# HGRN2 scan: level scores computed as 64×64 blocks into one PSUM tile, with matching evacuation into the score matrix

A Trainium2 kernel in Tile, reviewed for correctness before it was run.

## The reference

~~~python
import math
import jax, jax.numpy as jnp
from jax import lax
import numpy as np
D_MODEL = 1024
BATCH = 1
SEQ = 512
DEPTH = 2
DEC_BATCH = 1
DEC_SEQ = 256
PAST_LEN = 128
N_MIXERS = 3
D_FF = 2816
NORM_EPS = 1e-6
HG_HEADS = 8
HG_KDIM = D_MODEL // HG_HEADS
HG_VDIM = D_MODEL // HG_HEADS
HG_CHUNK = 64
SW_HEADS = 16
SW_KV_HEADS = 4
SW_HEAD_DIM = D_MODEL // SW_HEADS
SW_WINDOW = 128
SW_BLOCK = 128
ROPE_THETA = 500000.0
ROPE_DIMS = SW_HEAD_DIM // 4
GRID_W = 64
NA_HEADS = 16
NA_HEAD_DIM = D_MODEL // NA_HEADS
NA_MAX_ROWS = 8
NA_COLS = 16
NA_QCOLS = 16
NA_KSPAN = NA_QCOLS + NA_COLS
N_LAYERS_A = len(range(0, DEPTH, N_MIXERS))
N_LAYERS_B = len(range(1, DEPTH, N_MIXERS))
N_LAYERS_C = len(range(2, DEPTH, N_MIXERS))
kernel_name = "hybrid_hgrn2_swa_natten_macaron_encoder"
F32 = jnp.float32
def rmsnorm(x, g):
    xf = x.astype(F32)
    y = xf * lax.rsqrt(jnp.mean(xf * xf, axis=-1, keepdims=True) + NORM_EPS)
    return (y * g.astype(F32)).astype(x.dtype)
def swiglu_ffn(x, w1, w2):
    gate, up = jnp.split(x @ w1, 2, axis=-1)
    return (jax.nn.silu(gate) * up) @ w2
def gla_chunk_scan(q, k, v, logf):
    B, T, H, K = q.shape
    V = v.shape[-1]
    C = HG_CHUNK
    N = T // C
    def to_chunks(a):
        return jnp.moveaxis(a.reshape(B, N, C, H, a.shape[-1]), 1, 0)
    qc, kc, vc, fc = to_chunks(q), to_chunks(k), to_chunks(v), to_chunks(logf)
    incl = jnp.asarray(np.tril(np.ones((C, C), dtype=bool)))
    def step(S, inp):
        qi, ki, vi, fi = inp
        qf, kf, vf = qi.astype(F32), ki.astype(F32), vi.astype(F32)
        b = jnp.cumsum(fi.astype(F32), axis=1)
        o_inter = jnp.einsum('bchk,bhkv->bchv', qf * jnp.exp(b), S)
        rel = b[:, :, None] - b[:, None, :]
        rel = jnp.where(incl[None, :, :, None, None], rel, -jnp.inf)
        A = jnp.einsum('bthk,btshk,bshk->bhts', qf, jnp.exp(rel), kf)
        o_intra = jnp.einsum('bhts,bshv->bthv', A, vf)
        b_end = b[:, -1]
        k_dec = kf * jnp.exp(b_end[:, None] - b)
        S_new = jnp.exp(b_end)[..., None] * S + jnp.einsum('bchk,bchv->bhkv', k_dec, vf)
        return S_new, (o_inter + o_intra).astype(v.dtype)
    S0 = jnp.zeros((B, H, K, V), F32)
    _, o = lax.scan(step, S0, (qc, kc, vc, fc))
    return jnp.moveaxis(o, 0, 1).reshape(B, T, H, V)
def hgrn2_mixer(x, w_in, w_o, g_norm, lb):
    B, T, _ = x.shape
    H, K, V = HG_HEADS, HG_KDIM, HG_VDIM
    q, i, g, f_fw, f_bw = jnp.split(x @ w_in, 5, axis=-1)
    q = q.reshape(B, T, H, K)
    i = i.reshape(B, T, H, V)
    def gates(fpre, lbd):
        lbd = lbd.astype(F32)
        f = lbd + (1.0 - lbd) * jax.nn.sigmoid(fpre.astype(F32))
        logf = jnp.log(f).reshape(B, T, H, K)
        k = (1.0 - f).reshape(B, T, H, K).astype(x.dtype)
        return k, logf
    k_f, logf_f = gates(f_fw, lb[0])
    k_b, logf_b = gates(f_bw, lb[1])
    o_fwd = gla_chunk_scan(q, k_f, i, logf_f)
    rev = lambda a: jnp.flip(a, axis=1)
    o_bwd = rev(gla_chunk_scan(rev(q), rev(k_b), rev(i), rev(logf_b)))
    o = (o_fwd + o_bwd).astype(F32)
    o = o * lax.rsqrt(jnp.mean(o * o, axis=-1, keepdims=True) + NORM_EPS)
    o = o * g_norm.astype(F32).reshape(H, V)
    o = o.reshape(B, T, H * V).astype(x.dtype) * jax.nn.silu(g)
    return o @ w_o
def rope_partial(x):
    T = x.shape[1]
    half = ROPE_DIMS // 2
    inv = jnp.exp(-jnp.arange(half, dtype=F32) * (2.0 / ROPE_DIMS) * math.log(ROPE_THETA))
    ang = jnp.arange(T, dtype=F32)[:, None] * inv[None, :]
    cos = jnp.cos(ang)[None, :, None, :]
    sin = jnp.sin(ang)[None, :, None, :]
    xr = x[..., :ROPE_DIMS].astype(F32)
    x1, x2 = xr[..., :half], xr[..., half:]
    rot = jnp.concatenate([x1 * cos - x2 * sin, x2 * cos + x1 * sin], axis=-1)
    return jnp.concatenate([rot.astype(x.dtype), x[..., ROPE_DIMS:]], axis=-1)
def window_gqa_mixer(x, w_qkv, w_o, sinks):
    B, T, _ = x.shape
    Hq, Hk, d = SW_HEADS, SW_KV_HEADS, SW_HEAD_DIM
    G = Hq // Hk
    L = SW_BLOCK
    nb = T // L
    q, k, v = jnp.split(x @ w_qkv, [Hq * d, Hq * d + Hk * d], axis=-1)
    q = rope_partial(q.reshape(B, T, Hq, d))
    k = rope_partial(k.reshape(B, T, Hk, d))
    v = v.reshape(B, T, Hk, d)
    pad = ((0, 0), (L, L), (0, 0), (0, 0))
    kb = jnp.pad(k, pad).reshape(B, nb + 2, L, Hk, d)
    vb = jnp.pad(v, pad).reshape(B, nb + 2, L, Hk, d)
    kband = jnp.concatenate([kb[:, :-2], kb[:, 1:-1], kb[:, 2:]], axis=2)
    vband = jnp.concatenate([vb[:, :-2], vb[:, 1:-1], vb[:, 2:]], axis=2)
    qb = q.reshape(B, nb, L, Hk, G, d)
    s = jnp.einsum('bnqhgd,bnkhd->bnhgqk', qb, kband).astype(F32) * (d ** -0.5)
    qpos = np.arange(nb)[:, None, None] * L + np.arange(L)[None, :, None]
    kpos = (np.arange(nb)[:, None, None] - 1) * L + np.arange(3 * L)[None, None, :]
    mask = (np.abs(kpos - qpos) <= SW_WINDOW) & (kpos >= 0) & (kpos < T)
    s = jnp.where(jnp.asarray(mask)[None, :, None, None], s, -jnp.inf)
    sink = sinks.astype(F32).reshape(Hk, G)[None, None, :, :, None, None]
    m = jnp.maximum(jnp.max(s, axis=-1, keepdims=True), sink)
    p = jnp.exp(s - m)
    denom = jnp.sum(p, axis=-1, keepdims=True) + jnp.exp(sink - m)
    o = jnp.einsum('bnhgqk,bnkhd->bnqhgd', (p / denom).astype(v.dtype), vband)
    return o.reshape(B, T, Hq * d) @ w_o
def neighbourhood_mixer(x, w_qkv, w_o, rpb):
    B, T, _ = x.shape
    H, d = NA_HEADS, NA_HEAD_DIM
    rows = T // GRID_W
    kr = min(NA_MAX_ROWS, rows)
    q, k, v = jnp.split(x @ w_qkv, 3, axis=-1)
    qg = q.reshape(B, rows, GRID_W, H, d)
    kg = k.reshape(B, rows, GRID_W, H, d)
    vg = v.reshape(B, rows, GRID_W, H, d)
    nqb = GRID_W // NA_QCOLS
    col_start = np.clip(np.arange(nqb) * NA_QCOLS - NA_COLS // 2, 0, GRID_W - NA_KSPAN)
    col_idx = col_start[:, None] + np.arange(NA_KSPAN)[None, :]
    qcol = np.arange(nqb)[:, None] * NA_QCOLS + np.arange(NA_QCOLS)[None, :]
    cs = np.clip(qcol - NA_COLS // 2, 0, GRID_W - NA_COLS)
    kcol = col_idx[:, None, :]
    col_valid = (kcol >= cs[..., None]) & (kcol < cs[..., None] + NA_COLS)
    dc = np.clip(kcol - qcol[..., None], -(NA_COLS - 1), NA_COLS - 1) + NA_COLS - 1
    bias_c = rpb.astype(F32)[:, :, dc]
    bias_c = jnp.where(jnp.asarray(col_valid)[None, None], bias_c, -jnp.inf)
    scale = d ** -0.5
    def row_block(r):
        rs = jnp.clip(r - kr // 2, 0, rows - kr)
        k_rows = lax.dynamic_slice_in_dim(kg, rs, kr, axis=1)
        v_rows = lax.dynamic_slice_in_dim(vg, rs, kr, axis=1)
        k_blk = k_rows[:, :, col_idx]
        v_blk = v_rows[:, :, col_idx]
        q_row = lax.dynamic_index_in_dim(qg, r, axis=1, keepdims=False)
        q_row = q_row.reshape(B, nqb, NA_QCOLS, H, d)
        s = jnp.einsum('bjqhd,bajchd->bhjqac', q_row, k_blk).astype(F32) * scale
        dr = rs + jnp.arange(kr) - r + NA_MAX_ROWS - 1
        bias = jnp.transpose(bias_c[:, dr], (0, 2, 3, 1, 4))
        s = s + bias[None]
        shp = s.shape
        p = jax.nn.softmax(s.reshape(shp[:4] + (kr * NA_KSPAN,)), axis=-1).reshape(shp)
        o = jnp.einsum('bhjqac,bajchd->bjqhd', p.astype(v.dtype), v_blk)
        return o.reshape(B, GRID_W, H * d)
    o = lax.map(row_block, jnp.arange(rows))
    o = jnp.moveaxis(o, 0, 1).reshape(B, T, H * d)
    return o @ w_o
def run_trunk(x, norm_g, final_norm_g, ffn_w1, ffn_w2, hg_w_in, hg_w_o, hg_g_norm, lb_all,
              sw_w_qkv, sw_w_o, sw_sinks, na_w_qkv, na_w_o, na_rpb):
    ia = ib = ic = 0
    for li in range(DEPTH):
        x = x + 0.5 * swiglu_ffn(rmsnorm(x, norm_g[li, 0]), ffn_w1[li, 0], ffn_w2[li, 0])
        h = rmsnorm(x, norm_g[li, 1])
        kind = li % N_MIXERS
        if kind == 0:
            mix = hgrn2_mixer(h, hg_w_in[ia], hg_w_o[ia], hg_g_norm[ia], lb_all[:, li])
            ia += 1
        elif kind == 1:
            mix = window_gqa_mixer(h, sw_w_qkv[ib], sw_w_o[ib], sw_sinks[ib])
            ib += 1
        else:
            mix = neighbourhood_mixer(h, na_w_qkv[ic], na_w_o[ic], na_rpb[ic])
            ic += 1
        x = x + mix
        x = x + 0.5 * swiglu_ffn(rmsnorm(x, norm_g[li, 2]), ffn_w1[li, 1], ffn_w2[li, 1])
    return rmsnorm(x, final_norm_g)
def setup_inputs(seed: int = 0) -> dict:
    key = jax.random.key(seed)
    ks = jax.random.split(key, 20)
    D = D_MODEL
    nrm = lambda k, shape, s: jax.random.normal(k, shape, F32) * s
    return {
        "x_prompt": nrm(ks[0], (BATCH, SEQ, D), 1.0),
        "x_sample": nrm(ks[1], (DEC_BATCH, DEC_SEQ, D), 1.0),
        "norm_g": 1.0 + nrm(ks[2], (DEPTH, 3, D), 0.02),
        "final_norm_g": 1.0 + nrm(ks[3], (D,), 0.02),
        "ffn_w1": nrm(ks[4], (DEPTH, 2, D, 2 * D_FF), D ** -0.5),
        "ffn_w2": nrm(ks[5], (DEPTH, 2, D_FF, D), D_FF ** -0.5),
        "hg_w_in": nrm(ks[6], (N_LAYERS_A, D, 5 * D), D ** -0.5),
        "hg_w_o": nrm(ks[7], (N_LAYERS_A, HG_HEADS * HG_VDIM, D), (HG_HEADS * HG_VDIM) ** -0.5),
        "hg_g_norm": 1.0 + nrm(ks[8], (N_LAYERS_A, HG_HEADS * HG_VDIM), 0.02),
        "hg_lb": nrm(ks[9], (2, DEPTH, HG_HEADS * HG_KDIM), 0.5),
        "sw_w_qkv": nrm(ks[10], (N_LAYERS_B, D, (SW_HEADS + 2 * SW_KV_HEADS) * SW_HEAD_DIM), D ** -0.5),
        "sw_w_o": nrm(ks[11], (N_LAYERS_B, SW_HEADS * SW_HEAD_DIM, D), (SW_HEADS * SW_HEAD_DIM) ** -0.5),
        "sw_sinks": nrm(ks[12], (N_LAYERS_B, SW_HEADS), 0.5),
        "na_w_qkv": nrm(ks[13], (N_LAYERS_C, D, 3 * NA_HEADS * NA_HEAD_DIM), D ** -0.5),
        "na_w_o": nrm(ks[14], (N_LAYERS_C, NA_HEADS * NA_HEAD_DIM, D), (NA_HEADS * NA_HEAD_DIM) ** -0.5),
        "na_rpb": nrm(ks[15], (N_LAYERS_C, NA_HEADS, 2 * NA_MAX_ROWS - 1, 2 * NA_COLS - 1), 0.1),
    }
def reference(x_prompt, x_sample, norm_g, final_norm_g, ffn_w1, ffn_w2, hg_w_in, hg_w_o,
              hg_g_norm, hg_lb, sw_w_qkv, sw_w_o, sw_sinks, na_w_qkv, na_w_o, na_rpb):
    lb_sm = jax.nn.softmax(hg_lb.astype(F32), axis=1)
    lb_all = jnp.cumsum(lb_sm, axis=1) - lb_sm[:, :1]
    y_prompt = run_trunk(x_prompt, norm_g, final_norm_g, ffn_w1, ffn_w2, hg_w_in, hg_w_o,
                         hg_g_norm, lb_all, sw_w_qkv, sw_w_o, sw_sinks, na_w_qkv, na_w_o, na_rpb)
    y_sample = run_trunk(x_sample, norm_g, final_norm_g, ffn_w1, ffn_w2, hg_w_in, hg_w_o,
                         hg_g_norm, lb_all, sw_w_qkv, sw_w_o, sw_sinks, na_w_qkv, na_w_o, na_rpb)
    return (y_prompt, y_sample)
_drawn_inputs = setup_inputs
def setup_inputs(seed=0):
    import zlib
    import numpy as np
    out = dict(_drawn_inputs(seed))
    spreads = {}
    factors = {'final_norm_g': 27.012,
     'hg_g_norm': 50.97,
     'sw_sinks': 200.0,
     'sw_w_qkv': 5.433,
     'sw_w_o': 5.441}
    for name, (base, spread) in spreads.items():
        noise = np.random.default_rng([zlib.crc32(name.encode()), seed]).standard_normal(out[name].shape)
        drawn = base * np.exp(spread * noise) if base else spread * noise
        out[name] = __import__('jax').numpy.asarray(drawn.astype(out[name].dtype))
    for name, factor in factors.items():
        out[name] = (out[name] * factor).astype(out[name].dtype)
    return out
~~~

## The kernel before

This version passed the check below.

Parts that the change does not touch are left out, as marked.

~~~python
import itertools
import math
from contextlib import ExitStack, nullcontext
import concourse.bass as bass
import concourse.tile as tile
from concourse import mybir
from concourse._compat import with_exitstack
F32 = mybir.dt.float32
F32R = mybir.dt.float32r
U8 = mybir.dt.uint8
AF = mybir.ActivationFunctionType
ALU = mybir.AluOpType
AX = mybir.AxisListType
P = 128
D = 1024
DFF = 2816
NC = D // P
NF = DFF // P
TA, TB = 512, 256
T = TA + TB
NBLK = T // P
EPS = 1e-6
HEADS = 8
LEVELS = 7
KV = 4
GQ = 4
HD = 64
RD = 16
NEG = -3.0e38
SEQS = ((0, TA), (TA, TB))
H = T // 2
HB = H // P
PLAIN = 2
GROUPS = (NF - PLAIN) // 4
WBUFS = 8
RAWBUFS = 4
SLOTS = 21
RING = 1024
UP = ("p1", "p7", "p2", "p5", "p4", "p6", "p3")
DOWN = ("p1", "p2", "p5", "p4", "p7", "p6", "p3")
FACTOR = {"p1": "b00", "p2": "b10", "p3": "b11", "p4": "t4", "p5": "t1", "p6": "t2", "p7": "t3"}
class Trunk:
    def __init__(self, ctx, tc, consts):
        self.tc, self.nc = tc, tc.nc
        pool = lambda name, **kw: ctx.enter_context(tc.tile_pool(name=name, bufs=1, **kw))
# ... lines 46 to 60 left out
    def ps(self, n=512):
        t = self.pp.tile([P, 512], F32, tag="ps", name=self.name("ps"), bufs=8)
        return t[:, :n]
    def tmp(self, n, dt=F32):
        tag, bufs, size = ("tA", 8, TA) if n > TB else ("tB", 2, TB)
        t = self.tp.tile([P, size], dt, tag=tag, name=self.name(tag), bufs=bufs)
        return t[:, :n]
    def big(self, shape, dt=F32):
        return self.ap.tile(shape, dt, tag="big", name=self.name("big"), bufs=SLOTS)
    def stat(self, n, bufs=16):
        t = self.sp.tile([P, 8], F32, tag="stat", name=self.name("stat"), bufs=bufs)
        return t[:, :n]
    def xt(self):
        return self.xp.tile([P, D], F32, tag="x", name=self.name("x"), bufs=NBLK)
    def pairs(self, tiles):
        return [[(t[:, 0, lo : lo + n], t[:, 1, lo : lo + n]) for t in tiles] for lo, n in SEQS]
    def setup(self, consts):
# ... lines 78 to 80 left out
        self.eps = cp.tile([P, 1], F32, name="eps")
# ... lines 82 to 86 left out
        self.identr = cp.tile([P, P], F32R, name="ident_r")
# ... lines 88 to 97 left out
        self.cols = cp.tile([P, n], F32, name="cols")
        nc.vector.tensor_copy(self.cols, pt)
    def load_tables(self):
        nc, cp = self.nc, self.cp
        sinks = self.consts[5]
        self.nsinks = cp.tile([P, KV * GQ], F32, name="nsinks")
# ... lines 104 to 121 left out
    def load_next(self):
        key, srcs, shape, how = self.queue.pop(0)
        raws = []
        for src in srcs:
            t = self.wp.tile([P, 1024], F32, tag="wr", name=self.name("wr"), bufs=RAWBUFS)
# ... lines 127 to 136 left out
    def wtile(self):
        return self.wp.tile([P, 1024], F32R, tag="w", name=self.name("w"), bufs=WBUFS)
# ... lines 139 to 146 left out
    def quad_steps(self, key, raws, srcs, order):
# ... lines 148 to 157 left out
        for i, src in enumerate(three):
            t = self.wp.tile([P, 512], F32, tag="s3", name=self.name("s3"), bufs=2)
# ... lines 160 to 163 left out
        def split(name, srcs, eng=None):
# ... lines 165 to 175 left out
            self.staged[(*key, name)] = (view(hi), view(lo), 1 if up else 2)
        own = {"p1": [a11], "p2": [a12], "p3": [a12], "p4": [a22], "p5": [a21], "p6": [a11], "p7": s3}
        second = lambda: nc.vector.tensor_add(a11, a11, a21)
        fourth = lambda: nc.vector.tensor_add(a12, a12, a11)
        after = {"p1": second, "p2": fourth} if up else {"p7": second, "p6": fourth}
        def step(name):
            split(name, own[name], nc.gpsimd if up and name == "p5" else None)
            if name in after:
                after[name]()
        return [(1 if up else 2, lambda name=name: step(name)) for name in order]
    def stage_next(self):
        if not self.loaded:
# ... lines 188 to 196 left out
    def take(self, key):
        while key not in self.staged:
            self.stage_next()
        return self.staged[key][:2]
    def done(self, key):
        self.held -= self.staged.pop(key)[2]
        self.ahead()
    def ahead(self):
        while self.queue or self.loaded:
            if not self.loaded:
                self.load_next()
            if self.held + self.loaded[0][1][0][0] > WBUFS:
                return
            self.stage_next()
    def later(self, *steps):
# ... lines 212 to 215 left out
    def mm3(self, out, a, b, first, last):
        nc = self.nc
        nc.tensor.matmul(out, a[0], b[0], start=first, stop=False)
        nc.tensor.matmul(out, a[0], b[1], start=False, stop=False)
        nc.tensor.matmul(out, a[1], b[0], start=False, stop=last)
    def split(self, src, hi, lo):
        self.nc.scalar.copy(hi, src)
        self.nc.vector.tensor_sub(lo, src, hi.bitcast(F32))
    def load_x(self, srcs):
        nc = self.nc
        self.x = [None] * NBLK
        last = None
        blocks = [srcs[s][lo : lo + P, :] for s, (_, n) in enumerate(SEQS) for lo in range(0, n, P)]
        for b, src in enumerate(blocks):
            self.x[b] = self.xt()
            with self.tc.issue_after(last) if last else nullcontext():
                last = nc.sync.dma_start(self.x[b], src).ins
            if b == HB - 1:
# ... lines 234 to 238 left out
        for b in range(HB):
            with self.tc.issue_after(order) if order else nullcontext():
                order = self.norm_block(b)
        self.turn(0, 0, 0)
# ... lines 243 to 247 left out
        def rest():
            for b in range(HB, NBLK):
                self.norm_block(b)
        self.later(rest, lambda: self.turn(1, 0, 0), lambda: self.turn(1, 1, 0), self.sums)
    def norm_block(self, b):
# ... lines 253 to 258 left out
        self.xn[b] = xn
        return last
    def turn(self, half, part, row):
        nc = self.nc
        feeds_ffn = row % 3 != 1
        if half == 0 and part == 0:
            if feeds_ffn:
                self.ops = {}
                self.tn = {}
            else:
                self.h = [self.big([P, 2, T], F32R) for _ in range(NC)]
        for m in range(4 * part, 4 * part + 4):
            pt = self.ps(H)
            for i in range(HB):
                src = self.xn[HB * half + i][:, m * P : (m + 1) * P]
                nc.tensor.transpose(pt[:, i * P : (i + 1) * P], src, self.ident)
            g = self.cols[:, row * NC + m : row * NC + m + 1]
            if feeds_ffn:
                nc.scalar.activation(self.block(part, half, m % 4), pt, AF.Copy, scale=g)
                continue
            hi, lo = (self.h[m][:, i, half * H : (half + 1) * H] for i in range(2))
            nc.scalar.activation(hi, pt, AF.Copy, scale=g)
            nc.vector.scalar_tensor_tensor(lo, pt, g, hi.bitcast(F32), ALU.mult, ALU.subtract)
        if feeds_ffn:
            for kp in range(2):
                self.put(f"b{part}{half}", kp, self.tn[(part, half)][:, kp])
    def block(self, part, half, k):
        if (part, half) not in self.tn:
            self.tn[(part, half)] = self.big([P, 2, 2, H])
        return self.tn[(part, half)][:, k // 2, k % 2, :]
    def put(self, name, kp, src):
        t = self.ops[(name, kp)] = self.big([P, 2, 2, H], F32R)
        self.split(src, t[:, :, 0, :], t[:, :, 1, :])
    def operand(self, name, k):
        t = self.ops[(name, k // 2)]
        return t[:, k % 2, 0, :], t[:, k % 2, 1, :]
    def mix(self, b11, b12, b21, b22, put):
        sub = self.nc.vector.tensor_sub
        sub(b22, b12, b22)
        sub(b12, b11, b12)
        put("t1", b12)
        sub(b11, b11, b22)
        sub(b21, b21, b11)
        put("t4", b21)
        put("t3", b22)
        put("t2", b11)
    def sums(self):
        for kp in range(2):
            tiles = (self.tn[(i // 2, i % 2)][:, kp] for i in range(4))
            self.mix(*tiles, lambda name, src: self.put(name, kp, src))
    xn = [None] * NBLK
    def after_block(self, b, row):
        if row is None:
            self.final_block(b)
            return
        self.norm_block(b)
        if b % HB < HB - 1:
            return
        half = b // HB
        self.later(lambda: self.turn(half, 0, row), lambda: self.turn(half, 1, row))
        if half and row % 3 != 1:
            self.later(self.sums)
    def plan_ffn(self, tag, w1, w2):
        def up(i):
            gate, up = (w1[:, c * P : (c + 1) * P] for c in (i, NF + i))
            if i < PLAIN:
                self.plan((tag, i, 0), gate, (NC, P))
                self.plan((tag, i, 1), up, (NC, P))
            else:
                self.plan_quad((tag, i), (gate, up), (NC, P), UP)
        for g in range(GROUPS):
            for i in range(4 * g, 4 * g + 4):
                up(i)
            rows = w2[4 * g * P : (4 * g + 4) * P, :].rearrange("(a k p) c -> k p a c", p=P, k=2)
            srcs = [rows[k][:, :, c * 512 : (c + 1) * 512] for c in range(2) for k in range(2)]
            self.plan_quad((tag, "down", g), srcs, (2, 512), DOWN)
        for i in range(NF - 2, NF):
# ... lines 336 to 338 left out
    def up_plain(self, tag, j, half):
        pss = []
        for c in range(2):
            wh, wl = self.take((tag, j, c))
# ... lines 343 to 348 left out
            if half:
                self.done((tag, j, c))
            pss.append(ps)
        t = self.tmp(H)
        self.nc.scalar.activation(t, pss[0], AF.Silu)
        self.nc.vector.tensor_mul(t, t, pss[1])
        return t
    def product(self, key, name, src, ps, first, last):
        wh, wl = self.take((*key, name))
        for k in range(4):
            a, b = (wh[:, k, :], wl[:, k, :]), self.operand(src, k)
            for i, (x, y) in enumerate(((0, 0), (0, 1), (1, 0))):
                self.nc.tensor.matmul(
                    ps,
                    a[x],
                    b[y],
                    start=first and k == 0 and i == 0,
                    stop=k == 3 and i == 2,
                    skip_group_check=True,
                )
        self.done((*key, name))
    def up_pair(self, tag, j):
# ... lines 371 to 374 left out
        p = lambda name, ps, first, last: self.product(key, name, FACTOR[name], ps, first, last)
        p("p1", a, True, False)
        nc.scalar.copy(v, a)
        p("p7", c, True, False)
        nc.scalar.copy(w, c)
        p("p2", a, False, True)
        nc.scalar.activation(a, a, AF.Silu)
        p("p5", d, True, False)
        nc.vector.tensor_sub(w, w, d)
        p("p4", c, False, True)
        p("p6", b, True, True)
        nc.vector.tensor_sub(v, v, b)
        nc.vector.tensor_sub(t, c, v)
        nc.vector.tensor_mul(t, t, a)
        yield t
        nc.vector.tensor_sub(w, w, v)
        p("p3", d, False, True)
        nc.vector.tensor_add(v, v, d)
        self.last_act = nc.scalar.activation(v, v, AF.Silu).ins
        self.last_dve = nc.vector.tensor_mul(w, v, w).ins
        yield w
    def down_quad(self, tag, g, hid):
# ... lines 397 to 404 left out
        for name in DOWN:
            wh, wl = self.take((tag, "down", g, name))
            chain = {"p2": "p1", "p4": "p5", "p3": "p7"}.get(name, name)
            for i in range(HB):
                if name == chain:
                    banks[(chain, i)] = self.ps()
                ps = banks[(chain, i)]
                sl = slice(i * P, (i + 1) * P)
                for kp in range(2):
                    h = hid[FACTOR[name]]
                    a, w = (h[:, kp, 0, sl], h[:, kp, 1, sl]), (wh[:, kp, :], wl[:, kp, :])
                    for q, (x, y) in enumerate(((0, 0), (0, 1), (1, 0))):
                        nc.tensor.matmul(
                            ps,
                            a[x],
                            w[y],
                            start=name == chain and kp == 0 and q == 0,
                            stop=kp == 1 and q == 2,
                            skip_group_check=True,
                        )
                x22 = cols(HB + i, 1)
                dst = {"p2": cols(i, 0), "p4": cols(i, 1), "p3": cols(HB + i, 0)}.get(name, x22)
                self.add_x(dst, ps, -0.5 if name in ("p1", "p5") else 0.5)
            self.done((tag, "down", g, name))
        if g == GROUPS - 1:
# ... lines 430 to 433 left out
    def add_x(self, x, ps, c):
        if c == 1.0:
            self.nc.vector.tensor_add(x, ps, x)
        else:
            self.nc.vector.scalar_tensor_tensor(x, ps, c, x, ALU.mult, ALU.add)
    def ffn(self, tag, next_row):
        for g in range(GROUPS):
            hid = {}
            def put(name, src, kp):
                if name not in hid:
                    hid[name] = self.big([P, 2, 2, H], F32R)
                self.split(src, hid[name][:, kp, 0, :], hid[name][:, kp, 1, :])
            def gather(ts, kp):
                self.mix(ts[0], ts[1], ts[2], ts[3], lambda name, src: put(name, src, kp))
            if g == 0:
                ts = {}
                for half in range(2):
                    for j in range(PLAIN):
                        t = ts[2 * j + half] = self.up_plain(tag, j, half)
                        name = f"b{j}{half}"
                        if name != "b01":
                            put(name, t, 0)
                gather(ts, 0)
                self.run_later(len(self.deferred))
            for kp in range(2):
# ... lines 459 to 461 left out
                for j in range(2):
                    for half, t in enumerate(self.up_pair(tag, 4 * g + 2 * kp + j)):
                        ts.append(t)
                        name = f"b{j}{half}"
                        if name != "b01":
                            put(name, t, kp)
                gather(ts, kp)
            self.down_quad(tag, g, hid)
        hids = []
        for j in range(NF - 2, NF):
            hid = self.big([P, 2, T], F32R)
            for half, t in enumerate(self.up_pair(tag, j)):
                self.split(t, *(hid[:, i, half * H : (half + 1) * H] for i in range(2)))
            hids.append(hid)
# ... lines 476 to 478 left out
        def add(b, k, hid):
            sl = slice(b * P, (b + 1) * P)
            for c in range(2):
                wh, wl = self.take((tag, "last", c))
# ... lines 483 to 485 left out
                self.mm3(banks[(b, c)], (hid[:, 0, sl], hid[:, 1, sl]), w, k == 0, k == 1)
                if b == NBLK - 1 and k:
                    self.done((tag, "last", c))
        for b in range(NBLK):
            for i, k in (((0, 0), (1, 0), (0, 1)), ((1, 1),))[b] if b < 2 else ((b, 0), (b, 1)):
                add(i, k, hids[k])
            for c in range(2):
# ... lines 493 to 496 left out
    def spill_x(self):
        self.spill = self.dp.tile([NBLK, P, D], F32, name=self.name("spill"))
        for b in range(NBLK):
            self.nc.scalar.dma_start(self.spill[b], self.x[b])
        self.x = [None] * NBLK
    def reload_x(self):
        for b in range(NBLK):
            self.x[b] = self.xt()
            self.nc.scalar.dma_start(self.x[b], self.spill[b])
# ... lines 506 to 508 left out
    def proj_tok(self, tag, evac):
        rest = None
        for gb in range(NBLK):
            s, b = (0, gb) if gb < 4 else (1, gb - 4)
            ps = self.ps()
            sl = slice(gb * P, (gb + 1) * P)
            for k in range(NC):
                key = (tag, k // 2)
# ... lines 517 to 521 left out
                if k % 2:
                    if gb == NBLK - 1:
                        self.done(key)
                    if k < NC - 1:
# ... lines 526 to 528 left out
            rest = evac(s, b, ps)
            if rest and gb == NBLK - 1:
                self.later(rest)
            yield
    @staticmethod
    def weave(main, feed, pieces, steps=LEVELS + 1):
        used = 0
        for i, _ in enumerate(main):
            while used * steps < (i + 1) * pieces:
                used += 1
# ... lines 539 to 542 left out
            pass
    def lower_bounds(self, row0):
        nc = self.nc
        a = self.cols[:, row0 : row0 + 32].rearrange("p (d l h) -> p d l h", d=2, l=2)
        buf = self.cp.tile([P, 6, 2, HEADS], F32, name="lb_buf")
        mx, e0, e1, den, lb, om = (buf[:, i] for i in range(6))
        a0, a1 = a[:, :, 0, :], a[:, :, 1, :]
        nc.vector.tensor_max(mx, a0, a1)
        nc.vector.tensor_sub(e0, a0, mx)
        nc.vector.tensor_sub(e1, a1, mx)
        nc.scalar.activation(buf[:, 1:3], buf[:, 1:3], AF.Exp)
        nc.vector.tensor_add(den, e0, e1)
        nc.vector.reciprocal(den, den)
        nc.vector.tensor_mul(e0, e0, den)
        nc.vector.tensor_sub(lb, e0, e0)
        nc.vector.tensor_scalar(om, lb, -1.0, 1.0, ALU.mult, ALU.add)
        self.lb, self.om_lb = lb, om
    def hgrn_proj(self, h, out):
        nc = self.nc
        qk = self.big([P, 2, T])
        qs, kd = qk[:, 0, :], qk[:, 1, :]
        f, q, k = (self.big([P, 2, T]) for _ in range(3))
        for c0, dst, func in ((0, qs, AF.Copy), (3, f[:, 1, :], AF.Sigmoid), (4, f[:, 0, :], AF.Sigmoid)):
            key = ("hgrn", h, c0)
            wh, wl = self.take(key)
            for s, (off, n) in enumerate(SEQS):
                ps = self.ps(n)
                for kk in range(NC):
                    b = tuple(self.h[kk][:, i, off : off + n] for i in range(2))
                    self.mm3(ps, (wh[:, kk, :], wl[:, kk, :]), b, kk == 0, kk == NC - 1)
                    if kk in ((1, 3, 5), (3,))[s]:
                        yield
                if s:
                    self.done(key)
                nc.scalar.activation(dst[:, off : off + n], ps, func)
                yield
        for d in range(2):
            fd, j = f[:, 1 - d, :], slice(h, h + 1)
            nc.vector.tensor_scalar(fd, fd, self.om_lb[:, d, j], self.lb[:, d, j], ALU.mult, ALU.add)
            nc.scalar.activation(k[:, d, :], fd, AF.Identity, bias=1.0, scale=-1.0)
            nc.vector.tensor_mul(q[:, 1 - d, :], qs, fd)
        nc.vector.tensor_add(kd, k[:, 0, :], k[:, 1, :])
        out.update(h=h, qs=qs, kd=kd, f=f, q=q, k=k)
    def halves(self, t, l, par, d):
        return t[:, d, :].rearrange("p (b g j) -> p b g j", g=2, j=1 << l)[:, :, par, :]
    def scan_scores(self, pss, lhs, rhs):
        nc = self.nc
        for b in range(NBLK):
            s, i = (0, b) if b < 4 else (1, b - 4)
            nc.tensor.matmul(pss[s][:, i * P : (i + 1) * P], lhs(b), rhs(b), start=True, stop=True)
    def hgrn_scan(self, hd, v):
        nc = self.nc
        h, qs, kd, f, q, k = (hd[n] for n in ("h", "qs", "kd", "f", "q", "k"))
        ka = self.big([P, 2, T])
        kop, A = ka[:, 0, :], ka[:, 1, :]
        totals = self.big([P, 2, T])
        blk = lambda t, b: t[:, b * P : (b + 1) * P]
        def put(level, pss):
            for s, (off, n) in enumerate(SEQS):
                dst = A[:, off : off + n]
                if level == 0:
                    nc.vector.tensor_copy(dst, pss[s])
                    continue
                nb = n // P
                m = self.masks[:, level, :].unsqueeze(1).to_broadcast([P, nb, P])
                r = lambda t: t.rearrange("p (b j) -> p b j", b=nb)
                nc.vector.copy_predicated(r(dst), m, r(pss[s]))
        tot, base = f, 0
        for l in range(LEVELS):
            c, J = T >> l, 1 << l
            kv = bass.AP(k.tensor, k.offset, [list(k.ap[0]), [2 * J, c // 2], [T + J, 2], [1, J]])
            nc.scalar.copy(kop.rearrange("p (b g j) -> p b g j", g=2, j=J), kv)
            def rhs(b):
                return bass.AP(
                    q.tensor, q.offset + b * P, [list(q.ap[0]), [2 * J, P // (2 * J)], [T + J, 2], [1, J]]
                )
            pss = [self.ps(n) for _, n in SEQS]
            self.scan_scores(pss, lambda b: blk(kop, b), rhs)
            put(l, pss)
            if l == 0:
                pss = [self.ps(n) for _, n in SEQS]
                self.scan_scores(pss, lambda b: blk(kd, b), lambda b: blk(qs, b))
                put(LEVELS, pss)
            part = [list(q.ap[0])]
            both = bass.AP(q.tensor, q.offset, part + [[T + J, 2], [2 * J, c // 2], [1, J]])
            t = bass.AP(tot.tensor, tot.offset + base + 1, [list(tot.ap[0]), [T - 1, 2], [2, c // 2], [0, J]])
            nc.vector.tensor_mul(both, both, t)
            for d in range(2):
                xv = self.halves(k, l, d, d)
                t = tot[:, 1 - d, base + 1 - d : base + c : 2].unsqueeze(2).to_broadcast([P, c // 2, J])
                nc.vector.tensor_mul(xv, xv, t)
            nbase = 0 if l == 0 else base + c
            nc.vector.tensor_mul(
                totals[:, :, nbase : nbase + c // 2], tot[:, :, base : base + c : 2], tot[:, :, base + 1 : base + c : 2]
            )
            tot, base = totals, nbase
            yield
        F, Bk = 1, 0
        order = ((0, 0), (0, 1), (0, 2), (0, 4), (1, 1), (1, 2), (1, 3), (1, 5))
        kT = self.big([P, 8, P])
        S = self.big([P, 8, P])
        for half in range(2):
            pt = self.ps()
            for i in range(4):
                d, b = order[half * 4 + i]
                nc.tensor.transpose(pt[:, i * P : (i + 1) * P], blk(k[:, d, :], b), self.ident)
            nc.scalar.copy(kT[:, half * 4 : half * 4 + 4, :], pt.rearrange("p (a b) -> p a b", a=4))
        vb = lambda b: v[b][:, h * P : (h + 1) * P]
        pds = []
        for half in range(2):
            pd = self.ps()
            for i in range(4):
                d, b = order[half * 4 + i]
                nc.tensor.matmul(pd[:, i * P : (i + 1) * P], kT[:, half * 4 + i, :], vb(b), start=True, stop=True)
            pds.append(pd)
        state = {}
        for d, steps in ((0, ((0, None), (1, 0), (2, 1), (4, None))), (1, ((3, None), (2, 3), (1, 2), (5, None)))):
            for b, prev in steps:
                i = order.index((d, b))
                ds = pds[d][:, (i % 4) * P : (i % 4 + 1) * P]
                if prev is None:
                    nc.scalar.copy(S[:, i, :], ds)
                else:
                    dec = totals[:, 1 - d, base + b : base + b + 1]
                    nc.vector.scalar_tensor_tensor(S[:, i, :], S[:, order.index((d, prev)), :], dec, ds, ALU.mult, ALU.add)
                state[(d, b)] = S[:, i, :]
        yield
        pos = [self.ps(n) for _, n in SEQS]
        for b in range(NBLK):
            s, i = (0, b) if b < 4 else (1, b - 4)
            o = pos[s][:, i * P : (i + 1) * P]
            terms = [(blk(A, b), vb(b))]
            if (0, b - 1) in state and b != 4:
                terms.append((blk(q[:, F, :], b), state[(0, b - 1)]))
            if (1, b + 1) in state and b != 3:
                terms.append((blk(q[:, Bk, :], b), state[(1, b + 1)]))
            for j, (l_, r_) in enumerate(terms):
                nc.tensor.matmul(o, l_, r_, start=(j == 0), stop=(j == len(terms) - 1))
        for s, (off, n) in enumerate(SEQS):
            nb = n // P
            sq = self.tmp(n)
            nc.scalar.square(sq, pos[s])
            for b in range(nb):
                nc.scalar.copy(vb(off // P + b), pos[s][:, b * P : (b + 1) * P])
            nc.vector.tensor_reduce(
                self.hss[:, h, off // P : off // P + nb], sq.rearrange("p (b j) -> p b j", b=nb), AX.X, ALU.add
            )
    def plan_hgrn(self, w_in, w_o):
# ... lines 691 to 710 left out
    def hgrn(self, lb_row, gn_row, next_row):
# ... lines 712 to 716 left out
        self.hss = self.cp.tile([P, HEADS, NBLK], F32, name="hss")
        vs = {}
        def put_v(half):
            def f(s, b, ps):
                gb = SEQS[s][0] // P + b
                if gb not in vs:
                    vs[gb] = self.xt()
                nc.scalar.copy(vs[gb][:, half * 512 : (half + 1) * 512], ps)
            return f
        self.drain(self.proj_tok("v0", put_v(0)))
        scan = lambda hd: self.hgrn_scan(hd, vs)
# ... lines 728 to 738 left out
        for h in range(HEADS - 1):
            self.weave(scan(heads[h]), feed, 18 + 24 * (h == 3) - (lead if h == HEADS - 2 else 0))
        self.drain(feed)
        rs = self.cp.tile([P, HEADS, NBLK], F32, name="hrs")
# ... lines 743 to 748 left out
        def put_g(half):
            us = {}
            def f(s, b, ps):
                sg = self.tmp(512)
                nc.scalar.activation(sg, ps, AF.Silu)
                off, n = SEQS[s]
                nb = n // P
                u = self.tmp(512)
                for i in range(4):
                    h = half * 4 + i
                    nc.vector.scalar_tensor_tensor(
                        u[:, i * P : (i + 1) * P],
                        vs[off // P + b][:, h * P : (h + 1) * P],
                        rs[:, h, off // P + b : off // P + b + 1],
                        sg[:, i * P : (i + 1) * P],
                        ALU.mult,
                        ALU.mult,
                    )
                us[(s, b)] = u
                if b < nb - 1:
                    return
                def rest():
                    for i in range(4):
# ... lines 772 to 774 left out
                        pt = self.ps(n)
                        for bb in range(nb):
                            nc.tensor.transpose(pt[:, bb * P : (bb + 1) * P], us[(s, bb)][:, i * P : (i + 1) * P], self.ident)
                        gn = self.cols[:, gn_row + h : gn_row + h + 1]
                        hi, lo = uT[h][:, 0, off : off + n], uT[h][:, 1, off : off + n]
                        nc.scalar.activation(hi, pt, AF.Copy, scale=gn)
                        nc.vector.scalar_tensor_tensor(lo, pt, gn, hi.bitcast(F32), ALU.mult, ALU.subtract)
                return rest
            return f
        g0 = self.proj_tok("g0", put_g(0))
        for _ in range(lead):
# ... lines 786 to 793 left out
    def rotate(self, ps, heads, pos, t):
# ... lines 795 to 797 left out
        nc.scalar.copy(tv[:, :, RD:], x[:, :, RD:])
        c, sn = (self.rope[:, pos, i, :].unsqueeze(1) for i in range(2))
        h2 = RD // 2
        nc.vector.tensor_mul(tv[:, :, :RD], x[:, :, :RD], c.to_broadcast([P, heads, RD]))
        rv = self.tmp(heads * RD).rearrange("p (h d) -> p h d", d=RD)
        nc.vector.tensor_mul(rv[:, :, :h2], x[:, :, h2:RD], sn[:, :, :h2].to_broadcast([P, heads, h2]))
        nc.vector.tensor_mul(rv[:, :, h2:], x[:, :, :h2], sn[:, :, h2:].to_broadcast([P, heads, h2]))
        nc.vector.tensor_add(tv[:, :, :RD], tv[:, :, :RD], rv)
    def transpose_r(self, dst, src):
        self.nc.tensor.transpose(dst.bitcast(F32R), src, self.identr)
    def swa(self, next_row):
        nc = self.nc
# ... lines 810 to 813 left out
        def put_kv(s, b, ps):
            off, n = SEQS[s]
            gb = off // P + b
            st = self.big([P, KV, 2, P], F32R)
            kh, kl = st[:, :, 0, :], st[:, :, 1, :]
# ... lines 819 to 827 left out
            def rest():
                for g in range(KV):
# ... lines 830 to 832 left out
                    nc.scalar.copy(kT[g][:, :, gb * P : (gb + 1) * P], pt.rearrange("p (a b) -> p a b", a=2))
            return rest
        self.drain(self.proj_tok("kv", put_kv))
        qtok = {}
        def put_q(half):
            def f(s, b, ps):
                gb = SEQS[s][0] // P + b
                if half and gb % 3 == 0:
                    hold.append(self.big([P, 3, 512]))
                t = hold[gb // 3][:, gb % 3] if half else self.xt()[:, :512]
                self.rotate(ps, 512 // HD, b, t)
                for gg in range(2):
                    qtok[(s, b, half * 2 + gg)] = t[:, gg * 256 : (gg + 1) * 256]
            hold = []
            return f
        tiles = [None] * NC
        of = {}
        def units(gs):
            def alloc(g):
                if g not in of:
                    of[g] = self.big([P, 2, T])
                return of[g]
            for g in gs:
                for s, (off, n) in enumerate(SEQS):
                    for b in range(n // P):
                        q = lambda s=s, b=b, g=g: qtok[(s, b, g)]
                        yield Unit(self, s, b, g, q, kT, vv, lambda g=g: alloc(g))
        def split_out(gs):
            for g in gs:
                for i in range(2):
                    for s, (off, n) in enumerate(SEQS):
                        if s == 0:
                            tiles[2 * g + i] = self.big([P, 2, T], F32R)
                        t = tiles[2 * g + i]
                        hi, lo = t[:, 0, off : off + n], t[:, 1, off : off + n]
                        src = of[g][:, i, off : off + n]
                        nc.scalar.copy(hi, src)
                        nc.vector.tensor_sub(lo, src, hi.bitcast(F32))
# ... lines 871 to 881 left out
        extra.append((84, lambda: split_out((2,))))
        self.pipeline(list(units(range(KV))), extra)
        split_out((3,))
        self.drain(wo)
        self.drain(self.out_proj("sw_o", 1, tiles, next_row))
    def out_proj(self, tag, half, act, next_row):
        for c in range(2):
            for b in range(NBLK):
                ps = self.ps()
                sl = slice(b * P, (b + 1) * P)
                for i in range(4):
                    key = (tag, half, c, i // 2)
                    wh, wl = self.take(key)
                    t = act[half * 4 + i]
                    self.mm3(ps, (t[:, 0, sl], t[:, 1, sl]), (wh[:, i % 2, :], wl[:, i % 2, :]), i == 0, i == 3)
                    if i % 2 and b == NBLK - 1:
                        self.done(key)
                    if i == 1:
# ... lines 900 to 908 left out
    def final_block(self, b):
# ... lines 910 to 914 left out
        nc.vector.reciprocal(r, r)
        s, row = (0, b * P) if b * P < TA else (1, b * P - TA)
        width = 512 if b == NBLK - 1 else D
        for lo in range(0, D, width):
            sl = slice(lo, lo + width)
            nc.vector.scalar_tensor_tensor(y[:, sl], self.x[b][:, sl], r, self.g_final[:, sl], ALU.mult, ALU.mult)
            nc.sync.dma_start(outs[s][row : row + P, sl], y[:, sl])
# ... lines 922 to 925 left out
    def pipeline(self, units, extra):
        events = []
        def at(step, rank, *calls):
            events.append((step, rank, len(events), calls))
        for i, u in enumerate(units):
            t = 4 * i
            at(t - (3 if i else 5), 5, u.query)
            at(t - 2, 3.5, u.turn)
            for h in range(GQ):
                at(t + h // 2, 0, lambda u=u, h=h: u.scores(h))
            at(t + 2, 2, u.sink)
            for h in range(GQ):
                at(t + 1 + h // 2, 2, lambda u=u, h=h: u.exps(h))
            at(t + 2, 2, u.denominator)
            for j in range(u.nkb):
                at(t + 5 + j, 1, lambda u=u, j=j: u.probs(j))
                at(t + 7 + j, 4, lambda u=u, j=j: u.values(j))
            at(t + 6 + u.nkb, 4, u.finish)
        for step, call in extra:
            at(step, 3, call)
        for _, _, _, calls in sorted(events, key=lambda e: e[:3]):
            for c in calls:
                c()
class Unit:
    def __init__(self, k, s, b, g, q, kT, vv, of):
        self.k, self.s, self.b, self.g, self.q = k, s, b, g, q
        self.kT, self.vv, self.of = kT[g], vv, of
        self.off, n = SEQS[s]
        nb = n // P
        self.k0, self.k1 = max(b - 1, 0), min(b + 2, nb)
        self.nkb = self.k1 - self.k0
        self.nk = self.nkb * P
        self.band = k.band[:, (self.k0 - b + 1) * P : (self.k1 - b + 1) * P]
        self.keys = slice(self.off + self.k0 * P, self.off + self.k1 * P)
        self.split = {}
    def query(self):
# ... lines 962 to 972 left out
    def scores(self, i):
# ... lines 974 to 978 left out
        qi = self.qT[:, i * P : (i + 1) * P]
        nc.tensor.matmul(ps, qi, self.kT[:, 0, self.keys], start=True, stop=False)
        nc.tensor.matmul(ps, qi, self.kT[:, 1, self.keys], start=False, stop=True)
        h = self.g * GQ + i
        nc.vector.tensor_tensor_reduce(
# ... lines 984 to 1009 left out
    def probs(self, j):
        k = self.k
        pt = k.ps()
        for i in range(GQ):
            k.nc.tensor.transpose(pt[:, i * P : (i + 1) * P], self.sc[:, i, j * P : (j + 1) * P], k.ident)
        hi, lo = k.tmp(512, F32R), k.tmp(512, F32R)
        k.split(pt, hi, lo)
        self.split[j] = (hi, lo)
    def values(self, j):
        k, nc = self.k, self.k.nc
        if j == 0:
            self.po = k.ps()
        gb = self.off // P + self.k0 + j
        v = self.vv[gb // 3][:, gb % 3, self.g, :]
        hi, lo = self.split[j]
        nc.tensor.matmul(self.po, v, hi, start=(j == 0), stop=False)
        nc.tensor.matmul(self.po, v, lo, start=False, stop=(j == self.nkb - 1))
    def finish(self):
        k, nc = self.k, self.k.nc
        low = k.tmp(512)
        nc.scalar.copy(low[:HD, :], self.po[HD:, :])
        of = self.of()
        lo = self.off + self.b * P
        for par in range(2):
            r = lambda t: t.rearrange("p (c a q) -> p c a q", a=2, q=P)[:, :, par, :]
            nc.vector.tensor_add(of[par * HD : (par + 1) * HD, :, lo : lo + P], r(self.po[:HD, :]), r(low[:HD, :]))
@with_exitstack
def kernel_body(
# ... lines 1038 to 1102 left out
_INS = [
# ... lines 1104 to 1117 left out
_OUTS = [((1, TA, D), "float32"), ((1, TB, D), "float32")]
def kernel(**inputs):
# ... lines 1120 to 1128 left out
    for name, a in given.items():
        arrays[f"in_{name}_dram"] = a
        args.append(nc.dram_tensor(f"in_{name}_dram", a.shape, _mybir.dt.from_np(a.dtype), kind="ExternalInput").ap())
    for i, (shape, dtype) in enumerate(_OUTS):
        dt = _mybir.dt.from_np(_np.dtype(dtype))
        args.append(nc.dram_tensor(f"out_{i}_dram", shape, dt, kind="ExternalOutput").ap())
# ... lines 1135 to 1140 left out
~~~

## The change

At every level below the last, the useful (key, query) pairs of a 128-token block lie inside its two diagonal 64×64 blocks; at the last level they fill the two off-diagonal ones. The change computes only those blocks, with the two key halves on PSUM partitions 0–63 and 64–127. All six token blocks of a level then fit in one 384-column bank instead of two banks. The evacuation copies or mask-copies half as many elements per partition, and the last level needs no mask.

~~~diff
--- before.py
+++ after.py
@@ -584,46 +584,48 @@
         nc.vector.tensor_add(kd, k[:, 0, :], k[:, 1, :])
         out.update(h=h, qs=qs, kd=kd, f=f, q=q, k=k)
     def halves(self, t, l, par, d):
         return t[:, d, :].rearrange("p (b g j) -> p b g j", g=2, j=1 << l)[:, :, par, :]
-    def scan_scores(self, pss, lhs, rhs):
-        nc = self.nc
+    def scan_scores(self, lhs, rhs):
+        ps = self.ps(NBLK * 64)
         for b in range(NBLK):
-            s, i = (0, b) if b < 4 else (1, b - 4)
-            nc.tensor.matmul(pss[s][:, i * P : (i + 1) * P], lhs(b), rhs(b), start=True, stop=True)
+            for par in range(2):
+                rows = slice(par * 64, (par + 1) * 64)
+                self.nc.tensor.matmul(ps[rows, b * 64 : (b + 1) * 64], lhs(b)[:, rows], rhs(b, par), start=True, stop=True)
+        return ps
     def hgrn_scan(self, hd, v):
         nc = self.nc
         h, qs, kd, f, q, k = (hd[n] for n in ("h", "qs", "kd", "f", "q", "k"))
         ka = self.big([P, 2, T])
         kop, A = ka[:, 0, :], ka[:, 1, :]
         totals = self.big([P, 2, T])
         blk = lambda t, b: t[:, b * P : (b + 1) * P]
-        def put(level, pss):
-            for s, (off, n) in enumerate(SEQS):
-                dst = A[:, off : off + n]
-                if level == 0:
-                    nc.vector.tensor_copy(dst, pss[s])
+        def put(level, ps):
+            for par in range(2):
+                rows = slice(par * 64, (par + 1) * 64)
+                c = 1 - par if level == LEVELS - 1 else par
+                dst = A.rearrange("p (b c j) -> p b c j", c=2, j=64)[rows, :, c, :]
+                src = ps[rows, :].rearrange("p (b j) -> p b j", j=64)
+                if level in (0, LEVELS - 1):
+                    nc.vector.tensor_copy(dst, src)
                     continue
-                nb = n // P
-                m = self.masks[:, level, :].unsqueeze(1).to_broadcast([P, nb, P])
-                r = lambda t: t.rearrange("p (b j) -> p b j", b=nb)
-                nc.vector.copy_predicated(r(dst), m, r(pss[s]))
+                m = self.masks[rows, level, c * 64 : (c + 1) * 64].unsqueeze(1).to_broadcast([64, NBLK, 64])
+                nc.vector.copy_predicated(dst, m, src)
         tot, base = f, 0
         for l in range(LEVELS):
             c, J = T >> l, 1 << l
             kv = bass.AP(k.tensor, k.offset, [list(k.ap[0]), [2 * J, c // 2], [T + J, 2], [1, J]])
             nc.scalar.copy(kop.rearrange("p (b g j) -> p b g j", g=2, j=J), kv)
-            def rhs(b):
-                return bass.AP(
-                    q.tensor, q.offset + b * P, [list(q.ap[0]), [2 * J, P // (2 * J)], [T + J, 2], [1, J]]
-                )
-            pss = [self.ps(n) for _, n in SEQS]
-            self.scan_scores(pss, lambda b: blk(kop, b), rhs)
-            put(l, pss)
+            def rhs(b, par):
+                part = list(q.ap[0])
+                if J == 64:
+                    return bass.AP(q.tensor, q.offset + b * P + (0 if par else T + J), [part, [1, J]])
+                at = q.offset + b * P + par * 64
+                return bass.AP(q.tensor, at, [part, [2 * J, 64 // (2 * J)], [T + J, 2], [1, J]])
+            put(l, self.scan_scores(lambda b: blk(kop, b), rhs))
             if l == 0:
-                pss = [self.ps(n) for _, n in SEQS]
-                self.scan_scores(pss, lambda b: blk(kd, b), lambda b: blk(qs, b))
-                put(LEVELS, pss)
+                own = lambda b, par: qs[:, b * P + par * 64 : b * P + (par + 1) * 64]
+                put(LEVELS, self.scan_scores(lambda b: blk(kd, b), own))
             part = [list(q.ap[0])]
             both = bass.AP(q.tensor, q.offset, part + [[T + J, 2], [2 * J, c // 2], [1, J]])
             t = bass.AP(tot.tensor, tot.offset + base + 1, [list(tot.ap[0]), [T - 1, 2], [2, c // 2], [0, J]])
             nc.vector.tensor_mul(both, both, t)
~~~

## The check

The check is the build for the chip, then a run in the instruction-level simulator with its race detector on. The run must end, and the outputs must be finite and agree with the reference within bounds. The ways it can end:

A. it passes
B. a data race: two accesses to the same memory (SBUF, PSUM or DRAM) that nothing orders, a PSUM bank conflict among them
C. a semaphore race: a wait that different increments can meet, or an increment or clear that is not ordered with a wait and can change what the wait sees
D. deadlock or hang: instructions wait on each other for ever, whether the build finds the cycle, the simulator stops, or the run times out
E. NaN or inf turns up in an output or on the way
F. wrong values: finite, but they differ from the reference by more than the check allows
G. a read of memory that was never written or still holds another tile's data, or an access out of bounds
H. the build refuses the kernel: no space, an operand or instruction that the hardware rules do not allow, or a check of the builder such as low-precision accumulation
I. the chip stops the program with an error

## The review, before the run

**Which pairs are needed.** At level `l`, keys pair with queries in the other half of the same 2J group, J = `1 << l`.
- For l = 0..5, 2J ≤ 64, so every pair lies in a diagonal 64×64 block.
- For l = 6, J = 64 and the pairs are exactly the two off-diagonal blocks.
- The own term (`LEVELS` = 7) is the diagonal.

So `c = 1 - par if level == LEVELS - 1 else par` selects the right columns for each key half.

**Query operand.** q[:, 1] is forward and q[:, 0] backward (`q[:, 1 - d, :]`).
- For J < 64, `at = q.offset + b * P + par * 64` with `[2 * J, 64 // (2 * J)], [T + J, 2], [1, J]` gives 64 columns in natural order.
- The largest offset is at b = 5, par = 1: 704 + (64 − 2J) + (768 + J) + (J − 1) = 1535 = 2T − 1, which is in bounds.
- For J = 64, par 0 holds the first-half (forward) keys and takes offset T + 64, which is forward q of the second half. par 1 takes offset 0, which is backward q of the first half. Both match `kop`.

**Coverage of A.** A comes from a reused slot, so every byte needs a write before `blk(A, b)` is read.
- Level 0 copies both diagonal blocks unconditionally, for all six b.
- Levels 7 and 1–5 then overwrite inside those blocks through `copy_predicated`, in the same order as before.
- Level 6 copies both off-diagonal blocks whole.
- Nothing predicated touches an off-diagonal block before level 6, and nothing remains unwritten. The old level-6 mask had to select the same off-diagonal pairs, so dropping it loses nothing.

**PSUM.** `self.ps(NBLK * 64)` is 384 fp32 columns, or 1536 bytes, inside one 2 KiB bank.
- Every matmul has `start=True, stop=True`. The Trainium skill's PSUM page says a start clears written-bits but not data, so later starts in the bank leave finished columns intact. The former code relied on the same property.
- No group spans two matmuls, so the two partition halves cannot disturb each other's accumulation.
- Both halves of all 384 columns are written before they are read.

**Ordering.** PE writes the bank and DVE reads it. The dependency could let DVE read rows 0–63 while the last par 1 matmul writes rows 64–127. Tile serializes same-bank pairs of two engines within a tensor, and those are different quadrants in any case. The in-place `tensor_mul(both, both, t)` and the next `nc.scalar.copy(kop...)` are ordered behind the matmuls by the same tracking as before.

**Slots.** Level 0 takes two ps tiles instead of four, and the other levels take one instead of two, out of eight. The interleaved `hgrn_proj` chain still holds one at a time. Pressure falls, so no new slot cycle appears.

**Shapes and scoping.** Destination, source and mask are all [64, 6, 64] and start at the same partition, 0 or 64, so no DVE operands are in mismatched quadrants. The `c` inside `put` is local and does not replace the loop's `c` used for `nbase`. `rhs` and `own` are called before `J` changes.

**Numerics.** Each kept score is the same fp32 contraction over 128 partitions. The unused products were discarded earlier and are mostly not computed now.

**Least trusted place.** `ps[rows, b * 64 : (b + 1) * 64]` with par 1 is a matmul output starting at PSUM partition 64, with M = 64 and no explicit tile position. No visible matmul in the kernel does this. The skill's TensorE page says the column tile follows the output's start partition and permits 64, so position (0, 64) is legal provided the builder derives it. The PSUM page notes that float32r matmuls force the full column group, but `kop`, `kd`, `q` and `qs` come from `self.big([P, 2, T])` with default F32, so that case does not arise. A builder refusal is the main remaining risk.

Chances: A 86%, B 2%, C 1%, D 1%, E 1%, F 3%, G 1%, H 4%, I 1%.

Forecast: A

## The result

The version passed the check. It also gave the right result on a Trainium2 chip.

## An earlier try

An earlier version of this change read memory that it had not written, or went out of bounds:

~~~text
RuntimeError: Attempt to read data for psum tensor ps_743_5154 (id: 207) accessed memory that's potentially conflicting with
  - ps_703_4885 (line 62, id: 199)
~~~

From that version to this one:

~~~diff
--- before.py
+++ after.py
@@ -579,62 +579,58 @@
         for d in range(2):
             fd, j = f[:, 1 - d, :], slice(h, h + 1)
             nc.vector.tensor_scalar(fd, fd, self.om_lb[:, d, j], self.lb[:, d, j], ALU.mult, ALU.add)
             nc.scalar.activation(k[:, d, :], fd, AF.Identity, bias=1.0, scale=-1.0)
             nc.vector.tensor_mul(q[:, 1 - d, :], qs, fd)
         nc.vector.tensor_add(kd, k[:, 0, :], k[:, 1, :])
         out.update(h=h, qs=qs, kd=kd, f=f, q=q, k=k)
     def halves(self, t, l, par, d):
         return t[:, d, :].rearrange("p (b g j) -> p b g j", g=2, j=1 << l)[:, :, par, :]
-    def scan_scores(self, pss, lhs, rhs, cross):
-        nc = self.nc
+    def scan_scores(self, lhs, rhs):
+        ps = self.ps(NBLK * 64)
         for b in range(NBLK):
-            s, i = (0, b) if b < 4 else (1, b - 4)
             for par in range(2):
                 rows = slice(par * 64, (par + 1) * 64)
-                col = i * P + (1 - par if cross else par) * 64
-                nc.tensor.matmul(pss[s][rows, col : col + 64], lhs(b)[:, rows], rhs(b, par), start=True, stop=True)
+                self.nc.tensor.matmul(ps[rows, b * 64 : (b + 1) * 64], lhs(b)[:, rows], rhs(b, par), start=True, stop=True)
+        return ps
     def hgrn_scan(self, hd, v):
         nc = self.nc
         h, qs, kd, f, q, k = (hd[n] for n in ("h", "qs", "kd", "f", "q", "k"))
         ka = self.big([P, 2, T])
         kop, A = ka[:, 0, :], ka[:, 1, :]
         totals = self.big([P, 2, T])
         blk = lambda t, b: t[:, b * P : (b + 1) * P]
-        def put(level, pss):
-            for s, (off, n) in enumerate(SEQS):
-                dst = A[:, off : off + n]
-                if level == 0:
-                    nc.vector.tensor_copy(dst, pss[s])
+        def put(level, ps):
+            for par in range(2):
+                rows = slice(par * 64, (par + 1) * 64)
+                c = 1 - par if level == LEVELS - 1 else par
+                dst = A.rearrange("p (b c j) -> p b c j", c=2, j=64)[rows, :, c, :]
+                src = ps[rows, :].rearrange("p (b j) -> p b j", j=64)
+                if level in (0, LEVELS - 1):
+                    nc.vector.tensor_copy(dst, src)
                     continue
-                nb = n // P
-                m = self.masks[:, level, :].unsqueeze(1).to_broadcast([P, nb, P])
-                r = lambda t: t.rearrange("p (b j) -> p b j", b=nb)
-                nc.vector.copy_predicated(r(dst), m, r(pss[s]))
+                m = self.masks[rows, level, c * 64 : (c + 1) * 64].unsqueeze(1).to_broadcast([64, NBLK, 64])
+                nc.vector.copy_predicated(dst, m, src)
         tot, base = f, 0
         for l in range(LEVELS):
             c, J = T >> l, 1 << l
             kv = bass.AP(k.tensor, k.offset, [list(k.ap[0]), [2 * J, c // 2], [T + J, 2], [1, J]])
             nc.scalar.copy(kop.rearrange("p (b g j) -> p b g j", g=2, j=J), kv)
             def rhs(b, par):
                 part = list(q.ap[0])
                 if J == 64:
                     return bass.AP(q.tensor, q.offset + b * P + (0 if par else T + J), [part, [1, J]])
                 at = q.offset + b * P + par * 64
                 return bass.AP(q.tensor, at, [part, [2 * J, 64 // (2 * J)], [T + J, 2], [1, J]])
-            pss = [self.ps(n) for _, n in SEQS]
-            self.scan_scores(pss, lambda b: blk(kop, b), rhs, J == 64)
-            put(l, pss)
+            put(l, self.scan_scores(lambda b: blk(kop, b), rhs))
             if l == 0:
-                pss = [self.ps(n) for _, n in SEQS]
                 own = lambda b, par: qs[:, b * P + par * 64 : b * P + (par + 1) * 64]
-                self.scan_scores(pss, lambda b: blk(kd, b), own, False)
-                put(LEVELS, pss)
+                put(LEVELS, self.scan_scores(lambda b: blk(kd, b), own))
             part = [list(q.ap[0])]
             both = bass.AP(q.tensor, q.offset, part + [[T + J, 2], [2 * J, c // 2], [1, J]])
             t = bass.AP(tot.tensor, tot.offset + base + 1, [list(tot.ap[0]), [T - 1, 2], [2, c // 2], [0, J]])
             nc.vector.tensor_mul(both, both, t)
             for d in range(2):
                 xv = self.halves(k, l, d, d)
                 t = tot[:, 1 - d, base + 1 - d : base + c : 2].unsqueeze(2).to_broadcast([P, c // 2, J])
                 nc.vector.tensor_mul(xv, xv, t)
             nbase = 0 if l == 0 else base + c
~~~

## Which parts matter

Each of these was run through the same check:

- the change without its part at lines 600 to 609 (from `def put(level, pss):`) of the kernel before: was refused by the build ("AssertionError: tensor_copy partition size mismatch: AP[0] has 128 partitions, AP[1] has 384 partitions /   line 741, in hgrn: self.weave(scan(heads[h]), feed, 18 + 24 * (h == 3) - (lead if h == HEADS - 2 else 0)) /   line 536, in weave: for i, _ in enumerate(main):")

## Why

The riskiest place is the content of the PSUM tile when VectorE reads it. In `scan_scores` each of the six values of `b` runs two matmuls. For `par` 0 the output is `ps[0:64, b*64:(b+1)*64]`, and for `par` 1 it is `ps[64:128, b*64:(b+1)*64]`. Six column blocks of 64 make 384, which is the whole of `self.ps(NBLK * 64)`, on both partition halves. `put` then reads `src = ps[rows, :]`, so every byte it reads was written by this tile's own matmuls.

The earlier try shows what the slip costs. It already computed the same 64×64 products, but placed them at `pss[s][rows, col : col + 64]` in the old 128-column layout. It wrote half of each block and left the other two quadrants untouched. Its `put` still read whole tiles: `nc.vector.tensor_copy(dst, pss[s])` at level 0, and `copy_predicated` with `r(pss[s])` elsewhere. The `ps` tag rotates eight slots, so the untouched quadrants held an earlier tile's data, and the simulator refused the read: "accessed memory that's potentially conflicting with - ps_703_4885". The message does not say which of the reads it was. The level 0 copy alone is enough to explain it, since it has no mask. Between the two versions the placement (with one PSUM tile per call of `scan_scores` instead of two) and the evacuation changed, so they decide the matter.

The second place is A, which sits in a reused `big` slot. The level 0 copy fills both diagonal blocks of all six token blocks. Levels 7 and 1 to 5 then overwrite parts of those blocks under a mask. The two off-diagonal blocks come only from level 6, through `if level in (0, LEVELS - 1)`. `blk(A, b)` is read as a matmul operand after all levels, so it is full by then. Had level 6 kept `c = par`, it would have overwritten the diagonal and left the off-diagonal unwritten (not run).

The third place is the query operand. For J below 64, `at` plus the pattern gives the 64 queries of the same half. The largest offset is 1535 of 1536. For J = 64 the line with `(0 if par else T + J)` gives forward queries of the second half to the first-half keys, and backward queries of the first half to the second-half keys. This agrees with `c = 1 - par`. Swapping the two offsets would give finite but wrong scores (not run).

Every matmul is a complete group with `start=True, stop=True`, so a later start in the same bank cannot spoil a sum that is still growing. Tile orders each VectorE read after the matmuls that write its source, and the race detector found nothing.

The run with the old `put` kept was refused with 128 against 384 partitions. There `pss[s]` indexes a row of the single tile, so its 384 columns become the leading dimension. This shows that the two halves of the change share an interface. It says nothing about values.

The evidence does not settle whether level 6 needed its mask dropped, as `copy_predicated` there was not run in this layout. The masks are built in lines left out above, so the claim that the old level 6 mask chose exactly the off-diagonal blocks rests on the passing result and on the algebra. Nothing shown measures the speed.

## On a chip

The simulator's refusal of stale bytes is a check that belongs to the simulator, and a pass alone does not prove how the hardware places an output that starts at partition 64. That gap is closed here, since the version also gave the right result on a Trainium2 chip; this rests on that reported run and on the code.

## The review in hindsight

The forecast was right. The step that decided it is "Both halves of all 384 columns are written before they are read", joined with the paragraph on coverage of A. These are the two places where a block-sparse product can leave stale bytes, and the earlier try failed at the first of them.

The PSUM sentence was stated without its count. Six blocks of 64 columns on each of two halves would have shown why it holds, and why a 128-column layout with the same matmuls would not. G was given 1%, which the coverage checks support for this version; unwritten quadrants were the fault of the earlier try, not of the layout reviewed. The concern about the tile position was reasonable to raise, and the build and the chip run closed it.

## What to carry to other kernels

When a change skips products that were thrown away later, check every reader of the output tile: an unmasked copy still reads the parts no longer written, and a masked copy that takes the whole tile as its source still has them in its access pattern. In a rotating slot those parts can hold an earlier tile's data, and the earlier try here was refused for that. Check that the writes cover the whole tile, or that each read is narrowed to the written blocks. Then check the same coverage in the destination, since a mask dropped or kept at one step decides which bytes it fills.
